# A change to a kernel

A Trainium2 kernel in Tile. Each change is traced through the code before it is run; then its result is given, and at the end why.

## The inputs

From the reference program:

~~~python
D_MODEL = 1024
BATCH = 1
SEQ = 256
DEPTH = 2
D_MIX = D_MODEL
CONV_CH = D_MIX // 2
SGU_CH = D_MIX - CONV_CH
CONV_GROUPS = 8
SGU_HEADS = 4
SGU_HEAD_DIM = SGU_CH // SGU_HEADS
CONV_WIDTH = 31
CHUNK = 128
D_IN = 2 * CONV_CH + 2 * SGU_CH
D_FF = 2816
N_EXPERTS = 8
TOP_K = 2
N_DENSE = (DEPTH + 1) // 2
N_MOE = DEPTH // 2
EPS = 1e-6
kernel_name = "hybrid_conv_gmlp_moe_block"
_drawn_inputs = setup_inputs
def setup_inputs(seed: int = 0) -> dict:
    key = jax.random.key(seed)
    ks = jax.random.split(key, 24)
    nrm = lambda k, shp, s: jax.random.normal(k, shp, jnp.float32) * s
    L = DEPTH
    return {
        "x": nrm(ks[0], (BATCH, SEQ, D_MODEL), 1.0),
        "norm_mix": 1.0 + nrm(ks[1], (L, D_MODEL), 0.05),
        "w_in": nrm(ks[2], (L, D_MODEL, D_IN), D_MODEL ** -0.5),
        "conv_w": nrm(ks[3], (L, CONV_WIDTH, 1, CONV_CH), CONV_WIDTH ** -0.5),
        "conv_b": nrm(ks[4], (L, CONV_CH), 0.02),
        "conv_ng": 1.0 + nrm(ks[5], (L, CONV_CH), 0.05),
        "conv_nb": nrm(ks[6], (L, CONV_CH), 0.02),
        "sgu_ng": 1.0 + nrm(ks[7], (L, SGU_CH), 0.05),
        "sgu_nb": nrm(ks[8], (L, SGU_CH), 0.02),
        "sgu_w": nrm(ks[9], (L, SGU_HEADS, CHUNK, CHUNK), CHUNK ** -0.5),
        "sgu_b": 1.0 + nrm(ks[10], (L, SGU_HEADS, CHUNK), 0.1),
        "w_out": nrm(ks[11], (L, D_MIX, D_MODEL), D_MIX ** -0.5),
        "norm_ffn": 1.0 + nrm(ks[12], (L, D_MODEL), 0.05),
        "ffn_wg": nrm(ks[13], (N_DENSE, D_MODEL, D_FF), D_MODEL ** -0.5),
        "ffn_wu": nrm(ks[14], (N_DENSE, D_MODEL, D_FF), D_MODEL ** -0.5),
        "ffn_wd": nrm(ks[15], (N_DENSE, D_FF, D_MODEL), D_FF ** -0.5),
        "moe_router": nrm(ks[16], (N_MOE, D_MODEL, N_EXPERTS), D_MODEL ** -0.5),
        "moe_wg": nrm(ks[17], (N_MOE, N_EXPERTS, D_MODEL, D_FF), D_MODEL ** -0.5),
        "moe_wu": nrm(ks[18], (N_MOE, N_EXPERTS, D_MODEL, D_FF), D_MODEL ** -0.5),
        "moe_wd": nrm(ks[19], (N_MOE, N_EXPERTS, D_FF, D_MODEL), D_FF ** -0.5),
        "norm_final": 1.0 + nrm(ks[20], (D_MODEL,), 0.05),
    }
def setup_inputs(seed=0):
    import zlib
    import numpy as np
    out = dict(_drawn_inputs(seed))
    spreads = {}
    factors = {'conv_nb': 3.632, 'sgu_nb': 3.929}
    for name, (base, spread) in spreads.items():
        noise = np.random.default_rng([zlib.crc32(name.encode()), seed]).standard_normal(out[name].shape)
        drawn = base * np.exp(spread * noise) if base else spread * noise
        out[name] = __import__('jax').numpy.asarray(drawn.astype(out[name].dtype))
    for name, factor in factors.items():
        out[name] = (out[name] * factor).astype(out[name].dtype)
    return out
~~~

## The kernel

This version passes the check below. Parts that the changes do not touch are left out, as marked.

~~~python
from contextlib import ExitStack
import concourse.bass as bass
import concourse.tile as tile
from concourse import mybir
from concourse._compat import with_exitstack
F32 = mybir.dt.float32
F32R = mybir.dt.float32r
I32 = mybir.dt.int32
AF = mybir.ActivationFunctionType
OP = mybir.AluOpType
AX = mybir.AxisListType
PSUM = bass.MemoryType.PSUM
P = 128
S = 256
NT = 2
D = 1024
KD = D // P
C = 512
NC4 = C // P
W = 31
PAD = W - 1
FF = 2816
KF = FF // P
E = 8
EPS = 1e-6
CHUNKS = [(0, 512), (512, 512), (1024, 512), (1536, 512), (2048, 512), (2560, 256)]
RAW_BUFS = 8
SPLIT_BUFS = 5
AHEAD = 3
NATIVE = (
    dict(gate0=(), a0=(), gate1=(), a1=(), v=(0, 1, 2, 3), u=(0, 1, 2, 3)),
    dict(gate0=(), a0=(), gate1=(), a1=(), v=(0, 1, 2, 3), u=(0, 1, 2, 3)),
)
PE_TAPS = (2, 2, 2, 4)
SGU_LAG = 2.0
@with_exitstack
def hybrid_trunk(
    ctx: ExitStack,
    tc: tile.TileContext,
    x, norm_mix, w_in, conv_w, conv_b, conv_ng, conv_nb, sgu_ng, sgu_nb, sgu_w, sgu_b,
    w_out, norm_ffn, ffn_wg, ffn_wu, ffn_wd, moe_router, moe_wg, moe_wu, moe_wd, norm_final,
    out,
):
    nc = tc.nc
    V = nc.vector
    A = nc.scalar
    G = nc.gpsimd
    T = nc.tensor
    consts = ctx.enter_context(tc.tile_pool(name="consts", bufs=1))
    rawp = ctx.enter_context(tc.tile_pool(name="raw", bufs=RAW_BUFS))
    splitp = ctx.enter_context(tc.tile_pool(name="split", bufs=SPLIT_BUFS))
    mmp = ctx.enter_context(tc.tile_pool(name="mm", bufs=6, space=PSUM))
    trp = ctx.enter_context(tc.tile_pool(name="tr", bufs=2, space=PSUM))
    xs = consts.tile([P, NT, D], F32, name="xs")
# ... lines 55 to 57 left out
    def mm_tile(name):
        return mmp.tile([P, 512], F32, name=name, tag="mm")
    def tr_tile(name="ptr"):
        return trp.tile([P, 512], F32, name=name, tag="tr")
    units = []
    def col_units(w, c0, n, native=()):
        wv = w.rearrange("(k p) f -> p k f", p=P)
        per = 2048 // n
        ids = []
        for k0 in range(0, KD, per):
            for h in ((2,) if k0 // per in native else (0, 1)):
                ids.append(len(units))
                units.append((wv[:, k0:k0 + per, c0:c0 + n], h, n))
        return ids
    def row_units(w, k0, k1, native=False):
        wv = w.rearrange("(k p) f -> p k f", p=P)
        ids = []
        for k in range(k0, k1, 2):
            for h in ((2,) if native else (0, 1)):
                ids.append(len(units))
                units.append((wv[:, k:k + 2, :], h, D))
        return ids
    plan = {}
# ... lines 81 to 84 left out
        for nm, c0 in (("v", 1536), ("u", 1024)):
# ... lines 86 to 93 left out
    for e in range(E):
        for ci, (c0, n) in enumerate(CHUNKS):
            plan["mg", e, ci] = col_units(moe_wg[0, e], c0, n)
            plan["mu", e, ci] = col_units(moe_wu[0, e], c0, n)
        plan["md", e] = row_units(moe_wd[0, e], 0, KF)
    st = dict(next=0, raw=None)
    ready = {}
    def unit_next():
        i = st["next"]
        st["next"] += 1
        ap, h, n = units[i]
        if h != 1:
            st["raw"] = rawp.tile([P, 2048], F32, name="wraw")
            nc.sync.dma_start(st["raw"].rearrange("p (k f) -> p k f", f=n), ap)
        if h == 2:
            ready[i] = (st["raw"], None)
            return
        src = st["raw"][:, h * 1024:(h + 1) * 1024]
        hi = splitp.tile([P, 1024], F32R, name="whi")
        lo = splitp.tile([P, 1024], F32R, name="wlo")
        A.activation(hi, src, AF.Copy)
        V.tensor_sub(lo, src, hi.bitcast(F32))
        ready[i] = (hi, lo)
    def unit(i):
        while st["next"] <= min(i + AHEAD, len(units) - 1):
            unit_next()
        return ready.pop(i)
    bg = []
    pace = dict(left=0.0)
    def step(us):
        pace["left"] += us
        while bg and pace["left"] > 0:
            cost, fn = bg.pop(0)
            pace["left"] -= cost
            fn()
        if not bg:
            pace["left"] = min(pace["left"], 0.0)
    def spend(us):
        pace["left"] -= us
    def flush():
        while bg:
            bg.pop(0)[1]()
        pace["left"] = 0.0
    def passes(bank, n, w, lo, xs_, c, t, first, last):
        sl = slice(t * P, (t + 1) * P)
        if lo is None:
            T.matmul(bank, xs_[2][:, c, sl], w, start=first, stop=last)
        else:
            T.matmul(bank, xs_[0][:, c, sl], w, start=first, stop=False)
            T.matmul(bank, xs_[0][:, c, sl], lo, start=False, stop=False)
            T.matmul(bank, xs_[1][:, c, sl], w, start=False, stop=last)
    def proj(ids, n, xs_, banks, mid=None):
        k = 0
        for j, i in enumerate(ids):
            hi, lo = unit(i)
            for q in range((2048 if lo is None else 1024) // n):
                for t, b in enumerate(banks):
                    ws = slice(q * n, (q + 1) * n)
                    passes(b[:, :n], n, hi[:, ws], None if lo is None else lo[:, ws], xs_, k, t, k == 0, k == KD - 1)
                k += 1
                step(len(banks) * n * (4 if lo is None else 3) / 2400)
            if mid is not None and j in mid:
                mid[j]()
    def down(ids, k0, as_, banks, first, last, mid=None, tail=0):
        k = k0
        nh = len(ids) - tail
        held = []
        us = 0.427 * len(banks)
        def mms(hi, lo, o, k, t, hs, f, z):
            sl = slice(t * P, (t + 1) * P)
            if lo is None:
                seq = ((hi, as_[2][:, k, sl]),)
            else:
                seq = ((hi, as_[0][:, k, sl]), (lo, as_[0][:, k, sl]), (hi, as_[1][:, k, sl]))
            for pi, (w, s) in enumerate(seq):
                for h in hs:
                    T.matmul(banks[t][h], s, w[:, o + h * 512:o + h * 512 + 512], start=(f and pi == 0),
                             stop=(z and pi == len(seq) - 1))
        for j, i in enumerate(ids):
            hi, lo = unit(i)
            for q in range(2 if lo is None else 1):
                if j < nh:
                    z = last and j == len(ids) - 1 and (q == 1 or lo is not None)
                    for t in range(len(banks)):
                        mms(hi, lo, q * D, k, t, (0, 1), first and j == 0 and q == 0, z)
                    step(us * (4 if lo is None else 3))
                else:
                    held.append((hi, lo, q * D, k))
                    for t in range(len(banks)):
                        mms(*held[-1], t, (0,), False, j == len(ids) - 1 and (q == 1 or lo is not None))
                    step(us * (2 if lo is None else 1.5))
                k += 1
            if mid is not None and ("unit", j) in mid:
                mid["unit", j]()
        if tail:
            mid["left"]()
            for n, it in enumerate(held):
                for t in range(len(banks)):
                    mms(*it, t, (1,), False, n == len(held) - 1)
                step(us * (2 if it[1] is None else 1.5))
                if n == (len(held) - 1) // 2:
                    mid["half"]()
            mid["right"]()
    ident = consts.tile([P, P], F32, name="ident")
# ... lines 198 to 200 left out
    trim = consts.tile([P, P], F32, name="trim")
# ... lines 202 to 204 left out
    ones = consts.tile([P, P], F32, name="ones")
    G.memset(ones, 1.0)
    blk = consts.tile([P, P], F32, name="blk")
# ... lines 208 to 210 left out
    cen = consts.tile([P, P], F32, name="cen")
    V.tensor_sub(cen, ident, blk)
    setup = tc.alloc_tile_pool(name="setup", bufs=1)
    rows = setup.tile([64, P], F32, name="rows")
# ... lines 215 to 220 left out
    crow = setup.tile([W * NC4, 2, P], F32, name="crow")
    nc.scalar.dma_start(crow, conv_w.rearrange("l w o (k p) -> (w o k) l p", p=P))
    vt = consts.tile([P, 64], F32, name="vt")
    cwt = consts.tile([P, 2, W * NC4], F32, name="cwt")
    ps = tr_tile()
# ... lines 226 to 232 left out
    gfin = consts.tile([P, D], F32, name="gfin")
    nc.scalar.dma_start(gfin, bass.AP(tensor=norm_final.tensor, offset=norm_final.offset, ap=[[0, P], [1, D]]))
    iot = consts.tile([P, P], F32, name="iot")
    gffn = consts.tile([P, D], F32, name="gffn")
    nc.scalar.dma_start(gffn, bass.AP(tensor=norm_ffn.tensor, offset=norm_ffn.offset + D, ap=[[0, P], [1, D]]))
    rw = consts.tile([P, KD, E], F32, name="rw")
    nc.scalar.dma_start(rw, moe_router[0].rearrange("(k p) e -> p k e", p=P))
    G.iota(iot, pattern=[[1, P]], base=-1024, channel_multiplier=0, allow_small_or_imprecise_dtypes=True)
    tri8 = consts.tile([P, E, E], F32, name="tri8")
# ... lines 242 to 244 left out
    trs = consts.tile([P, P], F32, name="trs")
# ... lines 246 to 248 left out
    smallp = ctx.enter_context(tc.tile_pool(name="small", bufs=2))
    def rsqrt_ops(o, v, n):
        st_ = {}
        def init():
            for nm, dt in (("t", I32), ("y", F32), ("z", F32)):
                tl = smallp.tile([P, 16], dt, name=f"rs_{nm}")
                st_[nm] = tl[:, :n]
            V.tensor_scalar(st_["t"], v.bitcast(I32), 1, None, op0=OP.logical_shift_right)
        def guess():
            V.tensor_scalar(st_["y"].bitcast(I32), st_["t"], -1.0, float(0x5F3759DF), op0=OP.mult, op1=OP.add)
        ops = [init, guess]
        for i in range(3):
            ops.append(lambda: V.tensor_tensor(st_["z"], st_["y"], st_["y"], op=OP.mult))
            ops.append(lambda: V.scalar_tensor_tensor(st_["z"], st_["z"], -0.5, v, op0=OP.mult, op1=OP.mult))
            ops.append(lambda i=i: V.scalar_tensor_tensor(o if i == 2 else st_["y"], st_["z"], 1.5, st_["y"],
                                                          op0=OP.add, op1=OP.mult))
        return ops
    def rsqrt(o, v, n):
        for op in rsqrt_ops(o, v, n):
            op()
    def weave(stream, items, start, gap):
        res = list(stream[:start])
        rest = list(stream[start:])
        for it in items:
            res.append(it)
            if not callable(it) and len(it) == 3:
                g = it[2]
                res[-1] = it[:2]
            else:
                g = gap
            res.extend(rest[:g])
            del rest[:g]
        return res + rest
    xp = tc.alloc_tile_pool(name="xt", bufs=1, side="right")
    class Stage:
        def __init__(self, g0, full, split=True):
            self.g0, self.full, self.split = g0, full, split
        def begin(self):
            self.xh = xp.tile([P, KD, S], F32R, name="xh") if self.split else None
            self.xl = xp.tile([P, KD, S], F32R, name="xl") if self.split else None
            self.xf = xp.tile([P, KD, S], F32, name="xf") if self.full else None
            self.ms = smallp.tile([P, NT, 2], F32, name="ms")
            self.r = smallp.tile([P, NT], F32, name="rstd")
            self.t = (self.xh, self.xl, self.xf)
        def quad(self, h, dve=False):
            if h == 0:
                self.begin()
            src = []
            for k2 in (2 * h, 2 * h + 1):
                ps = transpose_pair(xs, k2)
                src += [(2 * k2 + q, ps[:, q * S:(q + 1) * S]) for q in range(2)]
            if self.split:
                for k, ps in src:
                    A.activation(self.xh[:, k], ps, AF.Copy, scale=vt[:, self.g0 + k:self.g0 + k + 1])
                for k, ps in src:
                    V.scalar_tensor_tensor(self.xl[:, k], ps, vt[:, self.g0 + k:self.g0 + k + 1], self.xh[:, k].bitcast(F32),
                                           op0=OP.mult, op1=OP.subtract)
                spend(1.6)
            if self.full:
                for k, ps in src:
                    g = vt[:, self.g0 + k:self.g0 + k + 1]
                    if dve:
                        V.tensor_scalar(self.xf[:, k], ps, g, None, op0=OP.mult)
                    else:
                        A.activation(self.xf[:, k], ps, AF.Copy, scale=g)
        def squares(self, h, pool):
            for t in range(NT):
                sq = pool.tile([P, 512], F32, name="sq_scr", bufs=1)
                A.activation(sq, xs[:, t, h * 512:(h + 1) * 512], AF.Square, accum_out=self.ms[:, t, h:h + 1])
        def rstd(self):
            va = smallp.tile([P, 2, NT], F32, name="rms_v")
            V.tensor_scalar(va[:, 0], self.ms[:, :, 0], 1.0 / D, EPS, op0=OP.mult, op1=OP.add)
            V.scalar_tensor_tensor(va[:, 1], self.ms[:, :, 1], 1.0 / D, va[:, 0], op0=OP.mult, op1=OP.add)
            rsqrt(self.r, va[:, 1], NT)
            spend(2.6)
    def transpose_pair(src, k2):
        ps = tr_tile()
        for q in range(2):
            for t in range(NT):
                T.transpose(ps[:, q * S + t * P:q * S + (t + 1) * P], src[:, t, (2 * k2 + q) * P:(2 * k2 + q + 1) * P], ident)
        return ps
    def residual(bk, h):
        for t in range(NT):
            sl = slice(h * 512, (h + 1) * 512)
            V.tensor_tensor(xs[:, t, sl], xs[:, t, sl], bk[t][h], op=OP.add)
    def handover(bk, nxt, pool):
        def right():
            residual(bk, 1)
            nxt.squares(0, pool)
        return dict(left=lambda: residual(bk, 0), half=lambda: nxt.quad(0), right=right)
    def split_ps(h, l, ps):
        A.activation(h, ps, AF.Copy)
        V.tensor_sub(l, ps, h.bitcast(F32))
    def mixer(l, sg, nxt):
        with ExitStack() as c2:
            pool = c2.enter_context(tc.tile_pool(name=f"mix{l}", bufs=1))
            xt, r = sg.t, sg.r
            sgb = pool.tile([P, 2, C], F32, name="sgb")
            wst = pool.tile([P, 4, P], F32, name="wst")
            swr = pool.tile([P, 4, P], F32, name="swr")
            cpad = pool.tile([P, NC4, PAD + S], F32, name="cpad")
            G.memset(cpad[:, :, :PAD], 0.0)
            sig = pool.tile([P, NT, C], F32, name="sig")
            cg = pool.tile([P, NT, C], F32, name="cg")
            u = pool.tile([P, NT, C], F32, name="u")
            v = pool.tile([P, NT, C], F32, name="v")
            acc = pool.tile([P, NC4, S], F32, name="acc")
            xc = pool.tile([P, NC4, S], F32, name="xc")
            y = pool.tile([P, KD, S], F32, name="y")
            def taps(c):
                def tap(w):
                    wv = cwt[:, l, w * NC4 + c:w * NC4 + c + 1]
                    src = cpad[:, c, w:w + S]
                    if w == 0:
                        V.tensor_scalar(acc[:, c], src, wv, vt[:, 32 + 4 * l + c:33 + 4 * l + c], op0=OP.mult, op1=OP.add)
                    else:
                        V.scalar_tensor_tensor(acc[:, c], src, wv, acc[:, c], op0=OP.mult, op1=OP.add)
                return [(0.4, lambda w=w: tap(w)) for w in range(W - PE_TAPS[c])]
            late = []
            def pe_conv(c, hold):
                m = PE_TAPS[c]
                hold["ps"] = tr_tile("pcen")
                for w in range(W - m, W):
                    dg = pool.tile([P, P], F32, name="dg", bufs=4)
                    A.activation(dg, cen, AF.Copy, scale=cwt[:, l, w * NC4 + c:w * NC4 + c + 1])
                    T.matmul(hold["ps"][:, :S], dg, cpad[:, c, w:w + S], start=(w == W - m), stop=False)
            def conv_norm(c, hold):
                sqc = pool.tile([P, S], F32, name="sqc", bufs=2)
                def centre():
                    if "ps" not in hold:
                        pe_conv(c, hold)
                    ps = hold["ps"]
                    T.matmul(ps[:, :S], cen, acc[:, c], start=(PE_TAPS[c] == 0), stop=True)
                    A.activation(sqc, ps[:, :S], AF.Square)
                    A.activation(xc[:, c], ps[:, :S], AF.Copy)
                def variance():
                    ps = tr_tile("pvar")
                    for t in range(NT):
                        T.matmul(ps[:, t * 2:t * 2 + 2], sqc[:, t * P:(t + 1) * P], blk[:, 0:128:64], start=True, stop=True)
                    hold["pv"] = ps
                va = smallp.tile([P, 4], F32, name="cvar")
                rs = smallp.tile([P, 4], F32, name="crs")
                rb = pool.tile([P, 4, 64], F32, name="crb", bufs=2)
                def spread():
                    A.activation(rb, rs[:, :, None].to_broadcast([P, 4, 64]), AF.Copy)
                def back_():
                    ps = hold["pb"] = tr_tile("prb")
                    for t in range(NT):
                        T.transpose(ps[:, t * P:(t + 1) * P], rb[:, t * 2:t * 2 + 2], ident)
                def scale_():
                    V.tensor_tensor(xc[:, c], xc[:, c], hold["pb"][:, :S], op=OP.mult)
                    i = 4 * l + c
                    fn = lambda: A.activation(y[:, c], xc[:, c], AF.Silu, scale=vt[:, 40 + i:41 + i], bias=vt[:, 48 + i:49 + i])
                    if late is not None and hold.get("late"):
                        late.append(fn)
                    else:
                        fn()
                items = [(0.0, centre, 6), (0.0, variance, 2)]
                items.append((0.08, lambda: V.tensor_scalar(va, hold["pv"][:, :4], EPS, None, op0=OP.add), 1))
                items += [(0.08, op, 1) for op in rsqrt_ops(rs, va, 4)]
                items += [(0.0, spread, 2), (0.0, back_, 2), (0.4, scale_, 1)]
                return items
            def glu(hf):
                cs = slice(hf * 256, (hf + 1) * 256)
                bk = [mm_tile("zg") for _ in range(NT)]
                mid = {}
                if hf == 0:
                    def second():
                        sg.quad(1)
                        sg.squares(1, pool)
                    mid[0] = second
                else:
                    mid[0] = lambda: to_channels(0)
                proj(plan[l, "gate", hf], 256, xt, bk, mid)
                if hf == 0:
                    sg.rstd()
                for t in range(NT):
                    A.activation(sig[:, t, cs], bk[t][:, :256], AF.Sigmoid, scale=r[:, t:t + 1])
                bk = [mm_tile("za") for _ in range(NT)]
                proj(plan[l, "a", hf], 256, xt, bk)
                for t in range(NT):
                    V.scalar_tensor_tensor(cg[:, t, cs], bk[t][:, :256], r[:, t:t + 1], sig[:, t, cs], op0=OP.mult, op1=OP.mult)
                spend(1.0)
            def to_channels(hf):
                ps = transpose_pair(cg, hf)
                A.activation(cpad[:, 2 * hf:2 * hf + 2, PAD:], ps.rearrange("p (c s) -> p c s", c=2), AF.Copy)
                if hf == 0:
                    hs = [dict(late=c == 0) for c in range(NC4)]
                    stream = taps(0)
                    for c in range(1, NC4):
                        stream += weave(taps(c), conv_norm(c - 1, hs[c - 1]), 2, 1)
                    bg.extend(stream)
                    chains["last"] = (conv_norm(3, hs[3]), hs[3])
            chains = {}
            glu(0)
            glu(1)
            def side_loads():
                nc.scalar.dma_start(swr, sgu_w[l].rearrange("h t s -> t h s"))
                for i, g in enumerate((sgu_ng, sgu_nb)):
                    nc.scalar.dma_start(sgb[:, i], bass.AP(tensor=g.tensor, offset=g.offset + l * C, ap=[[0, P], [1, C]]))
            bk = [mm_tile("zv") for _ in range(NT)]
            mid = {0: lambda: (to_channels(1), side_loads())}
            proj(plan[l, "v"], 512, xt, bk, mid)
            for t in range(NT):
                A.activation(v[:, t], bk[t], AF.Gelu, scale=r[:, t:t + 1])
            st6 = smallp.tile([P, 8, 6], F32, name="st6")
            mv = smallp.tile([P, 8, 2], F32, name="mv")
            va = smallp.tile([P, 8], F32, name="vva")
            rv = smallp.tile([P, 8], F32, name="rv")
            nb = smallp.tile([P, 8], F32, name="nb")
            def stats(i):
                t, h = divmod(i, 4)
                V.bn_stats(st6[:, i], v[:, t, h * P:(h + 1) * P])
            def centre_v():
                V.scalar_tensor_tensor(nb, mv[:, :, 0], -1.0, rv, op0=OP.mult, op1=OP.mult)
                for i in range(8):
                    t, h = divmod(i, 4)
                    A.activation(v[:, t, h * P:(h + 1) * P], v[:, t, h * P:(h + 1) * P], AF.Identity,
                                 scale=rv[:, i:i + 1], bias=nb[:, i:i + 1])
            items = [(0.2, lambda i=i: stats(i), 0) for i in range(8)]
            items += [(0.08, lambda i=i: V.bn_aggr(mv[:, i], st6[:, i]), 0) for i in range(8)]
            items.append((0.08, lambda: V.tensor_scalar(va, mv[:, :, 1], EPS, None, op0=OP.add), 1))
            items += [(0.08, op, 1) for op in rsqrt_ops(rv, va, 8)]
            items.append((0.08, centre_v, 6))
            for i in range(2):
                items.append((1.14, lambda i=i: V.tensor_tensor(v, v, sgb[:, i, None, :].to_broadcast([P, NT, C]),
                                                                op=(OP.mult, OP.add)[i]), 1))
            bg[:] = weave(bg, items, 5, 1)
            def mask_w():
                ps = tr_tile()
                for h in range(4):
                    T.transpose(ps[:, h * P:(h + 1) * P], swr[:, h], ident)
                V.tensor_tensor(wst, ps.rearrange("p (h t) -> p h t", h=4),
                                trim[:, None, :].to_broadcast([P, 4, P]), op=OP.mult)
                spend(0.7)
            bk = [mm_tile("zu") for _ in range(NT)]
            proj(plan[l, "u"], 512, xt, bk, {0: mask_w})
            for t in range(NT):
                A.activation(u[:, t], bk[t], AF.Gelu, scale=r[:, t:t + 1])
            sps = []
            for t in range(NT):
                sp = mm_tile("sp")
                sps.append(sp)
                for h in range(4):
                    T.matmul(sp[:, h * P:(h + 1) * P], wst[:, h], v[:, t, h * P:(h + 1) * P], start=True, stop=True)
            def gating(t, h):
                sl = slice(h * P, (h + 1) * P)
                V.scalar_tensor_tensor(u[:, t, sl], sps[t][:, sl], vt[:, 56 + 4 * l + h:57 + 4 * l + h], u[:, t, sl],
                                       op0=OP.add, op1=OP.mult)
            bg[0:0] = [(0.27, lambda t=t, h=h: gating(t, h)) for t in range(NT) for h in range(4)]
            while late:
                late.pop(0)()
            late = None
            step(SGU_LAG + 2.2)
            for c2_ in range(2):
                ps = transpose_pair(u, c2_)
                A.activation(y[:, 4 + c2_ * 2:6 + c2_ * 2], ps.rearrange("p (c s) -> p c s", c=2), AF.Copy)
            bk = [[mm_tile("wo") for _ in range(2)] for _ in range(NT)]
            down(plan[l, "og"], 4, (None, None, y), bk, True, False)
            ch, hold = chains["last"]
            oc = plan[l, "oc"]
            if PE_TAPS[3]:
                pe_conv(3, hold)
            flush()
            ch[0][1]()
            down(oc[:1], 0, (None, None, y), bk, False, False)
            for it in ch[1:]:
                it[1]()
            down(oc[1:], 2, (None, None, y), bk, False, True, handover(bk, nxt, pool), 1)
    def act_unit(pool, n, pg, pu, g_scale, name):
        sg = pool.tile([P, 512], F32, name=name, tag="msg", bufs=4)
        if g_scale is None:
            A.activation(sg[:, :n], pg[:, :n], AF.Silu)
            V.tensor_tensor(sg[:, :n], sg[:, :n], pu[:, :n], op=OP.mult)
        else:
            A.activation(sg[:, :n], pg[:, :n], AF.Silu, scale=g_scale)
            V.scalar_tensor_tensor(sg[:, :n], pu[:, :n], g_scale, sg[:, :n], op0=OP.mult, op1=OP.mult)
        return sg
    def dense(sg, nxt):
        with ExitStack() as c2:
            pool = c2.enter_context(tc.tile_pool(name="ffn", bufs=1))
            xt, r = sg.t, sg.r
            ah = pool.tile([P, KF, S], F32R, name="ah")
            al = pool.tile([P, KF, S], F32R, name="al")
            def transposes(ci, sgs):
                c0, n = CHUNKS[ci]
                for j2 in range(n // 256):
                    ps = tr_tile()
                    for q in range(2):
                        for t in range(NT):
                            o = j2 * 256 + q * P
                            T.transpose(ps[:, q * S + t * P:q * S + (t + 1) * P], sgs[t][:, o:o + P], ident)
                    k = c0 // P + j2 * 2
                    split_ps(ah[:, k:k + 2], al[:, k:k + 2], ps.rearrange("p (c s) -> p c s", c=2))
            def second():
                sg.quad(1)
                sg.squares(1, pool)
            pend = None
            for ci, (c0, n) in enumerate(CHUNKS):
                pg = [mm_tile("pg") for _ in range(NT)]
                proj(plan["fg", ci], n, xt, pg, {0: second} if ci == 0 else None)
                if ci == 0:
                    sg.rstd()
                if pend is not None:
                    transposes(*pend)
                pu = [mm_tile("pu") for _ in range(NT)]
                proj(plan["fu", ci], n, xt, pu)
                pend = (ci, [act_unit(pool, n, pg[t], pu[t], r[:, t:t + 1], "sg") for t in range(NT)])
            bk = [[mm_tile("pd") for _ in range(2)] for _ in range(NT)]
            ids = plan["fd"]
            down(ids[:4], 0, (ah, al), bk, True, False)
            transposes(*pend)
            down(ids[4:], 4, (ah, al), bk, False, True, handover(bk, nxt, pool), 4)
    def moe(sg):
        with ExitStack() as c2:
            pool = c2.enter_context(tc.tile_pool(name="moe", bufs=1))
            hh = pool.tile([P, NT, D], F32R, name="hh")
            hl = pool.tile([P, NT, D], F32R, name="hl")
            oh = pool.tile([P, NT, E, P], F32R, name="oh")
            pos = pool.tile([P, NT, E], F32, name="pos")
            gate = pool.tile([P, NT, E], F32, name="gate")
            cint = pool.tile([P, 1], I32, name="cint")
            top1 = pool.tile([P, NT, E], F32, name="top1")
            top2 = pool.tile([P, NT, E], F32, name="top2")
            sc = pool.tile([P, NT, E], F32, name="sc")
            l12 = pool.tile([P, 2, NT], F32, name="l12")
            dl = pool.tile([P, NT], F32, name="dl")
            g12 = pool.tile([P, 2, NT], F32, name="g12")
            cmax = pool.tile([P, 1], F32, name="cmax")
            rank = pool.tile([P, NT, E], F32, name="rank")
            sel = pool.tile([P, NT, E], F32, name="sel")
            lg = pool.tile([P, NT, E], F32, name="lg")
            pool = tc.alloc_tile_pool(name="route", bufs=1)
# ... lines 582 to 584 left out
            xg_ = pool.tile([P, NT, D], F32, name="xg_")
# ... lines 586 to 595 left out
            gt = pool.tile([P, NT, E, E], F32, name="gt")
            eq = pool.tile([P, NT, E, E], F32, name="eq")
# ... lines 598 to 610 left out
            def one_hot(e0):
                for t in range(NT):
                    V.tensor_tensor(oh[:, t, e0:e0 + 2], iot[:, None, :].to_broadcast([P, 2, P]),
                                    pos[:, t, e0:e0 + 2, None].to_broadcast([P, 2, P]), op=OP.is_equal)
# ... lines 615 to 623 left out
            pool = c2.enter_context(tc.tile_pool(name="experts", bufs=1))
            def gather(e0):
                xh = pool.tile([P, KD, 2 * P], F32R, name="xgh")
                xl = pool.tile([P, KD, 2 * P], F32R, name="xgl")
# ... lines 628 to 638 left out
            def back(e):
                pt = pool.tile([P, NT, P], F32R, name="pt", bufs=2)
                ps = tr_tile("ppt")
                for t in range(NT):
                    T.transpose(ps[:, t * P:(t + 1) * P], oh[:, t, e].bitcast(F32), ident)
                A.activation(pt, ps[:, :S].rearrange("p (t s) -> p t s", t=NT), AF.Copy)
                return pt
            ah = pool.tile([P, KF, P], F32R, name="mah")
            al = pool.tile([P, KF, P], F32R, name="mal")
            def transposes(ci, sg):
                c0, n = CHUNKS[ci]
                m = n // P
                ps = tr_tile()
                for q in range(m):
                    T.transpose(ps[:, q * P:(q + 1) * P], sg[:, q * P:(q + 1) * P], ident)
                k = c0 // P
                split_ps(ah[:, k:k + m], al[:, k:k + m], ps[:, :n].rearrange("p (c s) -> p c s", c=m))
            def combine(e, pd, pt, after=None):
                oh_ = pool.tile([P, 2, 512], F32R, name="eoh")
                ol_ = pool.tile([P, 2, 512], F32R, name="eol")
# ... lines 659 to 692 left out
            def slots(xg, e):
                o = (e % 2) * P
                return tuple(v[:, :, o:o + P] for v in xg)
# ... lines 696 to 748 left out
            def finish(t):
                ms = smallp.tile([P, 2], F32, name="fms")
                va = smallp.tile([P, 2], F32, name="fva")
                rf = smallp.tile([P, 1], F32, name="frs")
                for h2 in range(2):
                    sl = slice(h2 * 512, (h2 + 1) * 512)
                    sq = pool.tile([P, 512], F32, name="fsq", tag="msg", bufs=4)
                    A.activation(sq, xs[:, t, sl], AF.Square, accum_out=ms[:, h2:h2 + 1])
                V.tensor_scalar(va[:, 0:1], ms[:, 0:1], 1.0 / D, EPS, op0=OP.mult, op1=OP.add)
                V.scalar_tensor_tensor(va[:, 1:2], ms[:, 1:2], 1.0 / D, va[:, 0:1], op0=OP.mult, op1=OP.add)
                rsqrt(rf, va[:, 1:2], 1)
                for h2 in range(2):
                    sl = slice(h2 * 512, (h2 + 1) * 512)
                    V.scalar_tensor_tensor(xs[:, t, sl], xs[:, t, sl], rf, gfin[:, sl], op0=OP.mult, op1=OP.mult)
                    nc.sync.dma_start(ov[:, t, sl], xs[:, t, sl])
            for t in range(NT):
                finish(t)
    ctx.enter_context(tc.manual_schedule())
    stages = [Stage(0, True), Stage(16, False), Stage(8, True), Stage(24, True, False)]
    with tc.tile_pool(name="start", bufs=1) as pool:
        stages[0].quad(0)
        stages[0].squares(0, pool)
    mixer(0, stages[0], stages[1])
    dense(stages[1], stages[2])
    mixer(1, stages[2], stages[3])
    moe(stages[3])
_INS = ["x", "norm_mix", "w_in", "conv_w", "conv_b", "conv_ng", "conv_nb", "sgu_ng", "sgu_nb", "sgu_w", "sgu_b",
        "w_out", "norm_ffn", "ffn_wg", "ffn_wu", "ffn_wd", "moe_router", "moe_wg", "moe_wu", "moe_wd", "norm_final"]
_OUTS = [((1, S, D), "float32")]
def kernel(**inputs):
    import numpy as _np
    import concourse.bacc as _bacc
    from concourse.bass_utils import run_bass_kernel_spmd as _run
    nc = _bacc.Bacc("TRN2", target_bir_lowering=False, num_devices=1)
    arrays, args = {}, []
    for name in _INS:
        a = _np.ascontiguousarray(inputs[name])
        arrays[f"in_{name}_dram"] = a
        args.append(nc.dram_tensor(f"in_{name}_dram", a.shape, mybir.dt.from_np(a.dtype), kind="ExternalInput").ap())
    for i, (shape, dtype) in enumerate(_OUTS):
        args.append(nc.dram_tensor(f"out_{i}_dram", shape, mybir.dt.from_np(_np.dtype(dtype)), kind="ExternalOutput").ap())
# ... lines 790 to 794 left out
~~~

## The check

Each version is built for the chip and then run in the instruction-level simulator with its race detector on. The run must end, and the outputs must be finite and agree with the reference within bounds. A version can fail by a data race, a semaphore race, a deadlock, NaN or inf, wrong values, a read of memory that it has not written, or a refusal by the build. The simulator fills memory that was never written with NaN and refuses most reads of bytes that still belong to an earlier tile. Tile gives a tile its slot at its first write; tiles of one tag take their slots in the order in which the code first writes them, while other ready work may be reordered; a deadlock over slots is found when the kernel is built.

## Change 1, to the kernel above

~~~diff
--- before.py
+++ after.py
@@ -118,21 +118,27 @@
         while st["next"] <= min(i + AHEAD, len(units) - 1):
             unit_next()
         return ready.pop(i)
-    bg = []
-    pace = dict(left=0.0)
+    bulk, side = [], []
+    pace = dict(left=0.0, hold=0)
+    def pop():
+        if side and (pace["hold"] <= 0 or not bulk):
+            cost, fn, pace["hold"] = side.pop(0)
+        else:
+            cost, fn = bulk.pop(0)
+            pace["hold"] -= 1
+        pace["left"] -= cost
+        fn()
     def step(us):
         pace["left"] += us
-        while bg and pace["left"] > 0:
-            cost, fn = bg.pop(0)
-            pace["left"] -= cost
-            fn()
-        if not bg:
+        while (bulk or side) and pace["left"] > 0:
+            pop()
+        if not (bulk or side):
             pace["left"] = min(pace["left"], 0.0)
     def spend(us):
         pace["left"] -= us
     def flush():
-        while bg:
-            bg.pop(0)[1]()
+        while bulk or side:
+            pop()
         pace["left"] = 0.0
     def passes(bank, n, w, lo, xs_, c, t, first, last):
         sl = slice(t * P, (t + 1) * P)
@@ -266,19 +272,6 @@
     def rsqrt(o, v, n):
         for op in rsqrt_ops(o, v, n):
             op()
-    def weave(stream, items, start, gap):
-        res = list(stream[:start])
-        rest = list(stream[start:])
-        for it in items:
-            res.append(it)
-            if not callable(it) and len(it) == 3:
-                g = it[2]
-                res[-1] = it[:2]
-            else:
-                g = gap
-            res.extend(rest[:g])
-            del rest[:g]
-        return res + rest
     xp = tc.alloc_tile_pool(name="xt", bufs=1, side="right")
     class Stage:
         def __init__(self, g0, full, split=True):
@@ -315,12 +308,18 @@
             for t in range(NT):
                 sq = pool.tile([P, 512], F32, name="sq_scr", bufs=1)
                 A.activation(sq, xs[:, t, h * 512:(h + 1) * 512], AF.Square, accum_out=self.ms[:, t, h:h + 1])
+        def rstd_ops(self):
+            va = smallp.tile([P, 2, NT], F32, name="rms_v")
+            return [lambda: V.tensor_scalar(va[:, 0], self.ms[:, :, 0], 1.0 / D, EPS, op0=OP.mult, op1=OP.add),
+                    lambda: V.scalar_tensor_tensor(va[:, 1], self.ms[:, :, 1], 1.0 / D, va[:, 0], op0=OP.mult, op1=OP.add),
+                    ] + rsqrt_ops(self.r, va[:, 1], NT)
         def rstd(self):
-            va = smallp.tile([P, 2, NT], F32, name="rms_v")
-            V.tensor_scalar(va[:, 0], self.ms[:, :, 0], 1.0 / D, EPS, op0=OP.mult, op1=OP.add)
-            V.scalar_tensor_tensor(va[:, 1], self.ms[:, :, 1], 1.0 / D, va[:, 0], op0=OP.mult, op1=OP.add)
-            rsqrt(self.r, va[:, 1], NT)
-            spend(2.6)
+            for op in self.rstd_ops():
+                op()
+        def second(self, pool):
+            self.quad(1)
+            self.squares(1, pool)
+            side.extend((0.2, op, 0) for op in self.rstd_ops())
     def transpose_pair(src, k2):
         ps = tr_tile()
         for q in range(2):
@@ -365,63 +364,69 @@
                         V.scalar_tensor_tensor(acc[:, c], src, wv, acc[:, c], op0=OP.mult, op1=OP.add)
                 return [(0.4, lambda w=w: tap(w)) for w in range(W - PE_TAPS[c])]
             late = []
-            def pe_conv(c, hold):
-                m = PE_TAPS[c]
-                hold["ps"] = tr_tile("pcen")
-                for w in range(W - m, W):
-                    dg = pool.tile([P, P], F32, name="dg", bufs=4)
-                    A.activation(dg, cen, AF.Copy, scale=cwt[:, l, w * NC4 + c:w * NC4 + c + 1])
-                    T.matmul(hold["ps"][:, :S], dg, cpad[:, c, w:w + S], start=(w == W - m), stop=False)
-            def conv_norm(c, hold):
-                sqc = pool.tile([P, S], F32, name="sqc", bufs=2)
+            def pe_conv(cs, ps):
+                for c, o in cs:
+                    m = PE_TAPS[c]
+                    for w in range(W - m, W):
+                        dg = pool.tile([P, P], F32, name="dg", bufs=4)
+                        A.activation(dg, cen, AF.Copy, scale=cwt[:, l, w * NC4 + c:w * NC4 + c + 1])
+                        T.matmul(ps[:, o:o + S], dg, cpad[:, c, w:w + S], start=(w == W - m), stop=False)
+                    T.matmul(ps[:, o:o + S], cen, acc[:, c], start=(m == 0), stop=True)
+            def conv_norm(c0, m, silu_late=False):
+                n = 4 * m
+                hold = {}
+                sqc = pool.tile([P, 2, S], F32, name="sqc")
+                va = smallp.tile([P, 8], F32, name="cvar")
+                rs = smallp.tile([P, 8], F32, name="crs")
+                rb = pool.tile([P, 8, 64], F32, name="crb")
                 def centre():
-                    if "ps" not in hold:
-                        pe_conv(c, hold)
-                    ps = hold["ps"]
-                    T.matmul(ps[:, :S], cen, acc[:, c], start=(PE_TAPS[c] == 0), stop=True)
-                    A.activation(sqc, ps[:, :S], AF.Square)
-                    A.activation(xc[:, c], ps[:, :S], AF.Copy)
+                    ps = tr_tile("pcen")
+                    pe_conv([(c0 + q, q * S) for q in range(m)], ps)
+                    pv = ps[:, :m * S].rearrange("p (c s) -> p c s", c=m)
+                    A.activation(sqc[:, :m], pv, AF.Square)
+                    A.activation(xc[:, c0:c0 + m], pv, AF.Copy)
                 def variance():
-                    ps = tr_tile("pvar")
-                    for t in range(NT):
-                        T.matmul(ps[:, t * 2:t * 2 + 2], sqc[:, t * P:(t + 1) * P], blk[:, 0:128:64], start=True, stop=True)
-                    hold["pv"] = ps
-                va = smallp.tile([P, 4], F32, name="cvar")
-                rs = smallp.tile([P, 4], F32, name="crs")
-                rb = pool.tile([P, 4, 64], F32, name="crb", bufs=2)
+                    ps = hold["pv"] = tr_tile("pvar")
+                    for q in range(m):
+                        for t in range(NT):
+                            o = q * 4 + t * 2
+                            T.matmul(ps[:, o:o + 2], sqc[:, q, t * P:(t + 1) * P], blk[:, 0:128:64], start=True, stop=True)
                 def spread():
-                    A.activation(rb, rs[:, :, None].to_broadcast([P, 4, 64]), AF.Copy)
+                    A.activation(rb[:, :n], rs[:, :n, None].to_broadcast([P, n, 64]), AF.Copy)
                 def back_():
                     ps = hold["pb"] = tr_tile("prb")
-                    for t in range(NT):
-                        T.transpose(ps[:, t * P:(t + 1) * P], rb[:, t * 2:t * 2 + 2], ident)
+                    for q in range(m):
+                        for t in range(NT):
+                            o = q * 4 + t * 2
+                            T.transpose(ps[:, q * S + t * P:q * S + (t + 1) * P], rb[:, o:o + 2], ident)
                 def scale_():
-                    V.tensor_tensor(xc[:, c], xc[:, c], hold["pb"][:, :S], op=OP.mult)
-                    i = 4 * l + c
-                    fn = lambda: A.activation(y[:, c], xc[:, c], AF.Silu, scale=vt[:, 40 + i:41 + i], bias=vt[:, 48 + i:49 + i])
-                    if late is not None and hold.get("late"):
-                        late.append(fn)
-                    else:
-                        fn()
-                items = [(0.0, centre, 6), (0.0, variance, 2)]
-                items.append((0.08, lambda: V.tensor_scalar(va, hold["pv"][:, :4], EPS, None, op0=OP.add), 1))
-                items += [(0.08, op, 1) for op in rsqrt_ops(rs, va, 4)]
-                items += [(0.0, spread, 2), (0.0, back_, 2), (0.4, scale_, 1)]
+                    V.tensor_tensor(xc[:, c0:c0 + m], xc[:, c0:c0 + m],
+                                    hold["pb"][:, :m * S].rearrange("p (c s) -> p c s", c=m), op=OP.mult)
+                    for c in range(c0, c0 + m):
+                        i = 4 * l + c
+                        fn = lambda c=c, i=i: A.activation(y[:, c], xc[:, c], AF.Silu, scale=vt[:, 40 + i:41 + i],
+                                                           bias=vt[:, 48 + i:49 + i])
+                        if silu_late:
+                            late.append(fn)
+                        else:
+                            fn()
+                items = [(0.0, centre, 5), (0.0, variance, 2)]
+                items.append((0.08, lambda: V.tensor_scalar(va[:, :n], hold["pv"][:, :n], EPS, None, op0=OP.add), 1))
+                items += [(0.08, op, 1) for op in rsqrt_ops(rs[:, :n], va[:, :n], n)]
+                items += [(0.0, spread, 3), (0.0, back_, 2), (0.4 * m, scale_, 1)]
                 return items
             def glu(hf):
                 cs = slice(hf * 256, (hf + 1) * 256)
                 bk = [mm_tile("zg") for _ in range(NT)]
                 mid = {}
                 if hf == 0:
-                    def second():
-                        sg.quad(1)
-                        sg.squares(1, pool)
-                    mid[0] = second
+                    if l:
+                        mid[0] = lambda: sg.second(pool)
                 else:
                     mid[0] = lambda: to_channels(0)
                 proj(plan[l, "gate", hf], 256, xt, bk, mid)
                 if hf == 0:
-                    sg.rstd()
+                    flush()
                 for t in range(NT):
                     A.activation(sig[:, t, cs], bk[t][:, :256], AF.Sigmoid, scale=r[:, t:t + 1])
                 bk = [mm_tile("za") for _ in range(NT)]
@@ -433,13 +438,14 @@
                 ps = transpose_pair(cg, hf)
                 A.activation(cpad[:, 2 * hf:2 * hf + 2, PAD:], ps.rearrange("p (c s) -> p c s", c=2), AF.Copy)
                 if hf == 0:
-                    hs = [dict(late=c == 0) for c in range(NC4)]
-                    stream = taps(0)
-                    for c in range(1, NC4):
-                        stream += weave(taps(c), conv_norm(c - 1, hs[c - 1]), 2, 1)
-                    bg.extend(stream)
-                    chains["last"] = (conv_norm(3, hs[3]), hs[3])
-            chains = {}
+                    a0, a1 = taps(0), taps(1)
+                    m = max(len(a0), len(a1))
+                    for w in range(m):
+                        bulk.extend(a0[w:w + 1] + a1[w:w + 1])
+                    bulk.append((0.0, lambda: side.extend(conv_norm(0, 2, True))))
+                    bulk.extend(taps(2))
+                    bulk.append((0.0, lambda: side.extend(conv_norm(2, 1))))
+                    bulk.extend(taps(3))
             glu(0)
             glu(1)
             def side_loads():
@@ -473,7 +479,7 @@
             for i in range(2):
                 items.append((1.14, lambda i=i: V.tensor_tensor(v, v, sgb[:, i, None, :].to_broadcast([P, NT, C]),
                                                                 op=(OP.mult, OP.add)[i]), 1))
-            bg[:] = weave(bg, items, 5, 1)
+            side.extend([(0.0, lambda: None, 4)] + items)
             def mask_w():
                 ps = tr_tile()
                 for h in range(4):
@@ -495,21 +501,19 @@
                 sl = slice(h * P, (h + 1) * P)
                 V.scalar_tensor_tensor(u[:, t, sl], sps[t][:, sl], vt[:, 56 + 4 * l + h:57 + 4 * l + h], u[:, t, sl],
                                        op0=OP.add, op1=OP.mult)
-            bg[0:0] = [(0.27, lambda t=t, h=h: gating(t, h)) for t in range(NT) for h in range(4)]
+            side[0:0] = [(0.27, lambda t=t, h=h: gating(t, h), 0) for t in range(NT) for h in range(4)]
+            pace["hold"] = 3
             while late:
                 late.pop(0)()
-            late = None
             step(SGU_LAG + 2.2)
             for c2_ in range(2):
                 ps = transpose_pair(u, c2_)
                 A.activation(y[:, 4 + c2_ * 2:6 + c2_ * 2], ps.rearrange("p (c s) -> p c s", c=2), AF.Copy)
             bk = [[mm_tile("wo") for _ in range(2)] for _ in range(NT)]
             down(plan[l, "og"], 4, (None, None, y), bk, True, False)
-            ch, hold = chains["last"]
             oc = plan[l, "oc"]
-            if PE_TAPS[3]:
-                pe_conv(3, hold)
             flush()
+            ch = conv_norm(3, 1)
             ch[0][1]()
             down(oc[:1], 0, (None, None, y), bk, False, False)
             for it in ch[1:]:
@@ -540,15 +544,12 @@
                             T.transpose(ps[:, q * S + t * P:q * S + (t + 1) * P], sgs[t][:, o:o + P], ident)
                     k = c0 // P + j2 * 2
                     split_ps(ah[:, k:k + 2], al[:, k:k + 2], ps.rearrange("p (c s) -> p c s", c=2))
-            def second():
-                sg.quad(1)
-                sg.squares(1, pool)
             pend = None
             for ci, (c0, n) in enumerate(CHUNKS):
                 pg = [mm_tile("pg") for _ in range(NT)]
-                proj(plan["fg", ci], n, xt, pg, {0: second} if ci == 0 else None)
+                proj(plan["fg", ci], n, xt, pg, {0: lambda: sg.second(pool)} if ci == 0 else None)
                 if ci == 0:
-                    sg.rstd()
+                    flush()
                 if pend is not None:
                     transposes(*pend)
                 pu = [mm_tile("pu") for _ in range(NT)]
@@ -767,7 +768,10 @@
     stages = [Stage(0, True), Stage(16, False), Stage(8, True), Stage(24, True, False)]
     with tc.tile_pool(name="start", bufs=1) as pool:
         stages[0].quad(0)
-        stages[0].squares(0, pool)
+        stages[0].quad(1)
+        for h in range(2):
+            stages[0].squares(h, pool)
+        stages[0].rstd()
     mixer(0, stages[0], stages[1])
     dense(stages[1], stages[2])
     mixer(1, stages[2], stages[3])
~~~

### Trace

1. The diff, hunk by hunk.
- `bg` becomes `bulk` and `side`. `pop()` takes `side` when `pace["hold"] <= 0` or `bulk` is empty.
- `weave` is removed.
- `rstd_ops` and `second` are added. The rstd ops go to `side`.
- `pe_conv` and `conv_norm` now handle m channels. `pcen` and `prb` (tag tr, 2 slots) are used up to 512 columns, `pvar` up to 8. `sqc` and `crb` go to one buffer of double size. `cvar` and `crs` have 8 columns. `scale_` appends to `late` when `silu_late`.
- `glu(0)` calls `second` only for l=1, then `flush()`.
- `to_channels(0)` fills `bulk` with taps(0)/taps(1) interleaved, a launcher of `conv_norm(0, 2, True)`, taps(2), a launcher of `conv_norm(2, 1)`, and taps(3).
- The v items go to the end of `side` behind a no-op with hold 4.
- Gating goes to the front of `side`, hold is 3, and `late = None` is deleted.
- The last chain is built after `flush()`.
- Dense uses `sg.second`. Stage 0 is finished in the start pool.

2. Can `pop()` take from an empty list? `step` and `flush` guard with `bulk or side`. With `side` empty the else branch has a `bulk` entry, and with `bulk` empty the first branch is taken. Side entries are triples and bulk entries are pairs, including both launchers. This is closed by `if side and (pace["hold"] <= 0 or not bulk)`.

3. Is the rstd ready before its readers? For l=1 and dense, `second` queues 13 ops and `flush()` runs before Sigmoid or `act_unit` reads `r`. Stage 0 runs `rstd()` after both `squares`. `ms` is fully written in each case. Closed.

4. Do two accumulation groups in `pcen` disturb each other? For m=2, channel 0 runs its taps and the `cen` matmul with `stop=True` on columns 0:256. Channel 1 then begins with `start=True` on 256:512 of the same bank. By the Trainium skill's PSUM page, a first matmul clears written bits over the whole bank but not data, so an open group would be harmed. Channel 0's group is already complete, because `pe_conv` issues its last matmul inside the loop. The groups in `variance` are single matmuls. No harm here.

5. Are shapes and space sound? `sqc` was 2 × 1 KiB and is now 2 KiB. `crb` was 2 × 1 KiB and is now 2 KiB. `pv[:, :8]` matches `va[:, :8]`, and the rs tiles have 16 columns. The `prb` view is 2 × 256 against `xc[:, c0:c0+2]`. The vector multiply has one PSUM input. Legal.

6. When are taps 0 and 1 finished? `flush` sets left to 0, a0 runs with empty queues, and `spend(1.0)` gives -1. Gate1's first four k steps of 2·256·3/2400 = 0.64 clamp left at 0, and then `to_channels(0)` fills `bulk`. The rest of gate1 adds 2.56, a1 adds 5.12 and then spends 1.0, and v adds 8 × 1.707 = 13.65. The total is 20.33, which is 51 taps at 0.4, leaving about -0.07. PE_TAPS gives 29 + 29 = 58 taps before the launcher. `conv_norm(0, 2, True)` is therefore not queued when the v items are appended. Does taps(2) read `cpad` too early? `to_channels(1)` comes at 13.51, about tap 34, so no.

7. Order in `side` during u. Hold is far below zero, so the no-op goes first and sets hold 4. The budget is 13.65 - 0.7 (`mask_w`) - 0.07 = 12.88. The costs are:
- 4 taps 1.6, stats 1.6, aggr 0.64: 3.84.
- The EPS op and tap 56: 4.32.
- Init with tap 57, guess with tap 58: 5.28.
- The third rsqrt op 0.08, then the launcher at cost 0: 5.36. The convolution chain now stands behind all remaining v items.
- Eight further rsqrt ops with eight taps(2) entries: 9.20.
- `centre_v` 0.08 and its six taps: 11.68.
- The multiply by `sgb[:, 0]`: 12.82, leaving about 0.06.
- One tap: left is about -0.34.
The add of `sgb[:, 1]` stays queued when u's projection ends.

8. What does the spatial matmul read? `T.matmul(sp[...], wst[:, h], v[...])` is issued directly after u, with no flush. In traced order the add comes later, so dependencies make it wait behind the matmul's read. `v` lacks the `sgu_nb` term, which `setup_inputs` scales by 3.929. That is a finite error. The margin is narrow (about 0.06 against an op that still needs one tap first), but this count puts the add outside.

9. Who writes `y[:, 0]` and `y[:, 1]`? Only the Silu closure in `scale_` does: `fn = lambda c=c, i=i: A.activation(y[:, c], ...)`. For `conv_norm(0, 2, True)` the branch is `if silu_late: late.append(fn)`. The only drain is `while late: late.pop(0)()`, directly after the spatial matmuls. By step 7 the chain's first item, `centre`, has not run by then, since it stands behind the add. The chain also needs holds of 5, 2, 1, eleven 1s, 3 and 2 before `scale_`. No plausible timing slip brings it before the drain, which therefore sees an empty list.

10. Does a later place run them? `step(4.2)` raises left to about 3.86. Three taps, eight gatings (2.16) and the add bring it to about -0.64. The chain runs in `down(plan[l, "og"], ...)` or in `flush()`. `scale_` then appends two closures to `late`. The removed `late = None` was what made `late is not None` false and sent such a late Silu to `fn()` at once. The new test looks at `silu_late` alone. After `flush()` come `conv_norm(3, 1)`, `ch[0][1]()` and `down(oc[:1], 0, (None, None, y), ...)`, with no drain between. The two activations are never issued.

11. What does the matmul read? The `oc` units begin with k0 = 0, and `oc[1:]` begins at 2, so `oc[:1]` is one native unit with k = 0 and 1. It takes `as_[2][:, k, sl]`, which is `y[:, 0]` and `y[:, 1]`. In `y`, the writes reach channels 4 to 7 from `transpose_pair(u, ...)`, channel 2 from `conv_norm(2, 1)` with `silu_late` False, and channel 3 from the last chain. Channels 0 and 1 have no writer. `y` has its slot through the writes of 4 to 7, so nothing stops the read from being issued. It meets unwritten bytes, filled with NaN.

12. Slots of tag tr. At the two `transpose_pair(u, ...)` calls no `pvar` or `prb` is pending, since the convolution chain has not begun. During og no other tr tile is taken. In `flush` the chains run one after the other, each reading `pv` before writing `prb`. `sqc` and `crb` with one buffer are also used in that order. No cycle appears.

13. Weighing. The missing nb add is a probable finite error. The unissued Silus are certain on every schedule, because queue order is fixed while the code is traced. The first unit of `oc` in mixer 0 reads `y` channels 0 and 1 that nobody wrote. The forecast is a read of never-written memory. The same fault could instead be reported through the NaN that fills those bytes.

Verdict before the run: it reads memory that it has not written, or goes out of bounds (chance of passing: 3 in 100).

### Result

The version read memory that it had not written, or went out of bounds.

~~~text
RuntimeError: Attempt to read data for sbuf tensor y_225 (id: 45) accessed memory that's uninitialized
~~~

## Trying a fix

Steps 9 to 11 found it: `y_225` is likely mixer 0's `y`, whose channels 0 and 1 wait in `late`. Late Silus must issue directly after its drain. Step 8's add must precede the spatial matmul, and the gatings, delayed by that, must precede `transpose_pair(u, c2_)`.

~~~diff
--- before.py
+++ after.py
@@ -407,5 +407,5 @@
                         fn = lambda c=c, i=i: A.activation(y[:, c], xc[:, c], AF.Silu, scale=vt[:, 40 + i:41 + i],
                                                            bias=vt[:, 48 + i:49 + i])
-                        if silu_late:
+                        if silu_late and late is not None:
                             late.append(fn)
                         else:
@@ -480,5 +480,6 @@
                 items.append((1.14, lambda i=i: V.tensor_tensor(v, v, sgb[:, i, None, :].to_broadcast([P, NT, C]),
                                                                 op=(OP.mult, OP.add)[i]), 1))
-            side.extend([(0.0, lambda: None, 4)] + items)
+            done = []
+            side.extend([(0.0, lambda: None, 4)] + items + [(0.0, lambda: done.append("v"), 0)])
             def mask_w():
                 ps = tr_tile()
@@ -492,4 +493,6 @@
             for t in range(NT):
                 A.activation(u[:, t], bk[t], AF.Gelu, scale=r[:, t:t + 1])
+            while "v" not in done:
+                pop()
             sps = []
             for t in range(NT):
@@ -502,9 +505,13 @@
                 V.scalar_tensor_tensor(u[:, t, sl], sps[t][:, sl], vt[:, 56 + 4 * l + h:57 + 4 * l + h], u[:, t, sl],
                                        op0=OP.add, op1=OP.mult)
-            side[0:0] = [(0.27, lambda t=t, h=h: gating(t, h), 0) for t in range(NT) for h in range(4)]
+            side[0:0] = ([(0.27, lambda t=t, h=h: gating(t, h), 0) for t in range(NT) for h in range(4)]
+                         + [(0.0, lambda: done.append("u"), 0)])
             pace["hold"] = 3
             while late:
                 late.pop(0)()
+            late = None
             step(SGU_LAG + 2.2)
+            while "u" not in done:
+                pop()
             for c2_ in range(2):
                 ps = transpose_pair(u, c2_)
~~~

With `late` set to None, `scale_` issues both Silus at once, before `oc` reads them. The first marker puts the add ahead of the spatial matmul. That costs 1.54 more, so `step(4.2)` reaches only five gatings; the second marker forces the other three. The convolution chain still starts after the u transposes, so no `pvar` is pending there. A fault hidden in left-out lines or in later stages remains the main risk. Chance of passing: 88 in 100.

The patched version passed the check.

The run confirms the patched version as a whole; no chip ran it, and no hunk was tested alone. The patch cures the fault: `y[:, 0]` and `y[:, 1]` gain their writer before `oc` reads them. The markers put the `sgb[:, 1]` add and the last three gatings ahead of their readers. What it gives up is pacing: those operations are issued even when the budget is spent. The two queues and the two-channel chain stay.

## Why change 1 failed

A closure issues nothing until it is called, so an append after the last drain of its list is lost; this comes from the kernel's own code. Before the change `late = None` followed the drain, and the test `late is not None` then sent a late Silu to `fn()`.

The second rule covers the add: an operation that is issued after its reader does not reach that reader, since dependencies follow the traced order. Budget alone does not promise that a queued writer comes first. The old `weave` put the v items near the head of the one queue, between paced entries that included cheap chain items. A marker at the end of a group, with pops until it is reached, turns the order into a condition. The gatings need the same, as the add now eats into their budget.

A chip would be harmed too, because the code shows the two activations missing and the output projection would take whatever those bytes held (not run).

The trace in hindsight. The forecast was right. Step 10 decided it, with steps 7 and 9 showing that the drain comes before `scale_`. The recount agrees: 20.33 buys 51 taps of the 58, the budget in u is 12.88, and the multiply ends at 12.82 with the add still queued.

Step 12 says "During og no other tr tile is taken". That is false: the first og step lifts left from about -0.64 to 2.78, one tap follows, and `centre` takes `pcen` there. Four og steps add about 13.66, and the first chain needs about 10.56 before `scale_`, so its `pvar` and `prb` are also taken during og and not in `flush`, as step 12 has it. No cycle follows from it, since each of these tiles is read before the chain takes the next.

Step 11 leaned on left-out plan lines for `oc`; the message supports the `y` it named, not the instruction. The result did not test step 8's late `sgb[:, 1]` add, which the count from the code supports. The patched version issues that add before the spatial matmuls, so its pass does not show whether the add alone would have failed the check.

To carry over. When a change reorders paced closures, check for each deferred list that every append falls before its last drain or takes a direct path. When a line such as `late = None` is deleted, look for the branch that tested it. Where a reader outside the queue needs a queued result, make sure that the result is issued first, by pops up to a marker or by a flush, and do not rely on the budget.
